# A change to a kernel

A Trainium2 kernel in Tile. Each change is traced through the code before it is run; then its result is given, and at the end why.

## The inputs

From the reference program:

~~~python
D_MODEL = 1024
BATCH = 1
SEQ = 256
DEPTH = 2
D_FF = 2816
NORM_EPS = 1e-5
CONV_W = 3
HEAD_SIZE = 64
N_HEADS = D_MODEL // HEAD_SIZE
D_DECAY_LORA = 64
D_AAA_LORA = 64
D_MV_LORA = 32
D_GATE_LORA = 160
GN_EPS = 64e-5
N_MIX = 6
N_CONV = (DEPTH + 1) // 2
N_RWKV = DEPTH // 2
N_VRES = max(N_RWKV - 1, 0)
kernel_name = "hybrid_shortconv_rwkv7_macaron"
_drawn_inputs = setup_inputs
def setup_inputs(seed: int = 0) -> dict:
    key = jax.random.key(seed)
    ks = iter(jax.random.split(key, 40))
    nrm = lambda shape, scale: jax.random.normal(next(ks), shape, jnp.float32) * scale
    uni = lambda shape, lo, hi: jax.random.uniform(next(ks), shape, jnp.float32, lo, hi)
    D, F, H, N = D_MODEL, D_FF, N_HEADS, HEAD_SIZE
    R = N_RWKV
    return {
        "x": nrm((BATCH, SEQ, D), 1.0),
        "norm_g": 1.0 + nrm((DEPTH, 3, D), 0.02),
        "final_g": 1.0 + nrm((D,), 0.02),
        "ffn_w_gu": nrm((DEPTH, 2, D, 2 * F), D ** -0.5),
        "ffn_w_d": nrm((DEPTH, 2, F, D), F ** -0.5),
        "conv_w_in": nrm((N_CONV, D, 3 * D), D ** -0.5),
        "conv_w": nrm((N_CONV, CONV_W, D), CONV_W ** -0.5),
        "conv_w_out": nrm((N_CONV, D, D), D ** -0.5),
        "rwkv_mu": uni((R, N_MIX, D), 0.0, 1.0),
        "rwkv_w_rkv": nrm((R, 3, D, D), D ** -0.5),
        "rwkv_w0": uni((R, D), -5.0, 1.0),
        "rwkv_w1": nrm((R, D, D_DECAY_LORA), D ** -0.5),
        "rwkv_w2": nrm((R, D_DECAY_LORA, D), 0.1 * D_DECAY_LORA ** -0.5),
        "rwkv_a0": nrm((R, D), 0.1),
        "rwkv_a1": nrm((R, D, D_AAA_LORA), D ** -0.5),
        "rwkv_a2": nrm((R, D_AAA_LORA, D), 0.1 * D_AAA_LORA ** -0.5),
        "rwkv_g1": nrm((R, D, D_GATE_LORA), D ** -0.5),
        "rwkv_g2": nrm((R, D_GATE_LORA, D), D_GATE_LORA ** -0.5),
        "rwkv_k_k": 0.85 + nrm((R, D), 0.02),
        "rwkv_k_a": 1.0 + nrm((R, D), 0.02),
        "rwkv_r_k": nrm((R, H, N), 0.1),
        "rwkv_ln_w": 1.0 + nrm((R, D), 0.02),
        "rwkv_ln_b": nrm((R, D), 0.02),
        "rwkv_w_o": nrm((R, D, D), D ** -0.5),
        "rwkv_v0": 1.0 + nrm((N_VRES, D), 0.1),
        "rwkv_v1": nrm((N_VRES, D, D_MV_LORA), D ** -0.5),
        "rwkv_v2": nrm((N_VRES, D_MV_LORA, D), 0.1 * D_MV_LORA ** -0.5),
    }
def setup_inputs(seed=0):
    import zlib
    import numpy as np
    out = dict(_drawn_inputs(seed))
    spreads = {}
    factors = {'final_g': 21.532,
     'rwkv_w1': 8.0,
     'rwkv_w2': 8.0,
     'rwkv_a0': 2.925,
     'rwkv_a1': 4.096,
     'rwkv_a2': 3.281,
     'rwkv_k_k': 200.0,
     'rwkv_k_a': 6.442,
     'rwkv_ln_w': 58.918,
     'rwkv_ln_b': 61.254}
    for name, (base, spread) in spreads.items():
        noise = np.random.default_rng([zlib.crc32(name.encode()), seed]).standard_normal(out[name].shape)
        drawn = base * np.exp(spread * noise) if base else spread * noise
        out[name] = __import__('jax').numpy.asarray(drawn.astype(out[name].dtype))
    for name, factor in factors.items():
        out[name] = (out[name] * factor).astype(out[name].dtype)
    return out
~~~

## The kernel

This version passes the check below. Parts that the changes do not touch are left out, as marked.

~~~python
from collections import deque
from contextlib import ExitStack, contextmanager, nullcontext
from types import SimpleNamespace
import concourse.bass as bass
import concourse.tile as tile
from concourse import mybir
from concourse._compat import with_exitstack
from concourse.masks import make_identity
F32 = mybir.dt.float32
F32R = mybir.dt.float32r
AF = mybir.ActivationFunctionType
ALU = mybir.AluOpType
AX = mybir.AxisListType
T = 256
D = 1024
F = 2816
H = 16
KT = D // 128
FT = F // 128
KAPPA = 0.6065306597126334
class Trunk:
    def __init__(self, ctx, tc, bufs):
        self.tc, self.nc = tc, tc.nc
        nc = tc.nc
        self.const = ctx.enter_context(tc.tile_pool(name="const", bufs=1))
        self.rwp = ctx.enter_context(tc.tile_pool(name="rwp", bufs=1))
        self.front = ctx.enter_context(tc.tile_pool(name="front", bufs=1))
# ... lines 28 to 34 stand in the diff
        self.x = self.const.tile([128, 2, D], F32, name="x")
        self.nhalf = self.fixed_cols(8)
        nc.gpsimd.memset(self.nhalf, -0.5)
    def load(self, dst, src):
        return self.tc.keep_in_program_order(self.nc.sync.dma_start(dst, src))
    def mm(self, out, lhsT, rhs):
        self.tc.keep_in_program_order(self.nc.tensor.matmul(out, lhsT, rhs, start=True, stop=True))
    def tp(self, out, in_):
        self.tc.keep_in_program_order(self.nc.tensor.transpose(out=out, in_=in_, identity=self.ident))
    def fixed_cols(self, n):
        c0 = self.fixed_used
        self.fixed_used += n
        return self.fixed[:, c0:c0 + n]
    @contextmanager
    def wide_weights(self):
        with self.tc.tile_pool(name="wp", bufs=1, reuse_waits="tile") as self.wp:
            yield
    @contextmanager
    def banks(self, **bufs):
        with self.tc.tile_pool(name="ps", bufs=1, space=bass.MemoryType.PSUM, reuse_waits="tile") as ps:
            self.ps, self.bank_bufs = ps, bufs
            self.mm_tags = deque(bufs)
            yield
    def bank(self, tag, name=None):
        return self.ps.tile([128, 512], F32, tag=tag, name=name or tag, bufs=self.bank_bufs[tag])
    def mm_bank(self, name):
        self.mm_tags.rotate(-1)
        return self.bank(self.mm_tags[-1], name)
    def tr_bank(self, name):
        return self.trp.tile([128, 512], F32, tag="tr", name=name, bufs=2)
    def weights(self, src, shape, name, between=()):
        nc = self.nc
        raw = self.wp.tile(shape, F32, tag="raw", name="raw_" + name, bufs=self.raw_bufs)
        hi = self.wp.tile(shape, F32R, tag="whi", name="hi_" + name, bufs=self.hi_bufs)
        lo = self.wp.tile(shape, F32R, tag="wlo", name="lo_" + name, bufs=self.lo_bufs)
        n = shape[1] // (len(between) + 1)
        for i in range(len(between) + 1):
            ks = slice(i * n, i * n + n)
            if isinstance(src, tuple):
                self.load(raw[:, ks, 0], src[0][:, ks])
                self.load(raw[:, ks, 1], src[1][:, ks])
            else:
                self.load(raw[:, ks], src[:, ks])
            if i < len(between):
                between[i]()
            nc.scalar.copy(hi[:, ks], raw[:, ks])
            nc.vector.tensor_tensor(lo[:, ks], raw[:, ks], hi[:, ks].bitcast(F32), ALU.subtract)
        return hi, lo
    def product(self, out, xh, xl, wh, wl, start, stop, keep=lambda z: z):
        mm = self.nc.tensor.matmul
        keep(mm(out, xh, wh, start=start, stop=False))
        keep(mm(out, xh, wl, start=False, stop=False))
        keep(mm(out, xl, wh, start=False, stop=stop))
    def split(self, hi, lo, src, keep=lambda z: z):
        keep(self.nc.scalar.copy(hi, src))
        keep(self.nc.vector.tensor_tensor(lo, src, hi.bitcast(F32), ALU.subtract))
    def wide(self, shape, name, tag="xg", bufs=3):
        return self.front.tile(shape, F32, name=name, tag=tag, bufs=bufs)
    def bcast_row(self, row, name):
        g = self.wide([128, D], name, "g", 2)
        for h in range(2):
            hs = slice(h * 512, h * 512 + 512)
            self.load(g[:, hs], row[hs].partition_broadcast(128))
        return g
    def halves(self, t):
        nc, pool = self.nc, self.front
        junk = self.wide([128, D], "junk")
# ... lines 102 to 113 left out
    def norm_T(self, g_row, first=None):
# ... lines 115 to 119 left out
        def step(t, h):
# ... lines 121 to 125 left out
            def post():
                pt = self.tr_bank(f"xT{t}{h}")
# ... lines 128 to 171 left out
    def project_out(self, ah, al, kt, w, alpha, groups, step, out, kc=2):
# ... lines 173 to 176 left out
        for n in groups:
            ws = [self.weights(w[(k0 + kc * i) * 128:(k0 + kc * i + kc) * 128, :].rearrange("(k p) n -> p k n", p=128),
                               [128, kc, D], "o") for i in range(n)]
            last = k0 + kc * n == kt
# ... lines 181 to 204 left out
    def ffn_weights(self, w_gu, c=0, kh=0, between=()):
        wv = w_gu.rearrange("(k p) f -> p k f", p=128)
        return self.weights(tuple(wv[:, 4 * kh:4 * kh + 4, u * F + c * 256:u * F + c * 256 + 256] for u in range(2)),
                            [128, 4, 2, 256], "gu", between)
    def conv_weights(self, w_in, c=0, kh=0):
        wv = w_in.rearrange("(k p) f -> p k f", p=128)[:, 4 * kh:4 * kh + 4]
# ... lines 211 to 223 left out
        for kh in range(2):
# ... lines 225 to 233 left out
    def ffn(self, normed, w_gu, w_d, follow):
        nc, tc = self.nc, self.tc
        with tc.tile_pool(name="ffn", bufs=1, side="right", reuse_waits="tile") as pool, \
# ... lines 237 to 242 left out
            for c in range(FT // 2):
                ps = (normed.ps if normed.ps and c == 0 else
                      self.inner(normed, "gu", lambda c, kh: self.ffn_weights(w_gu, c, kh), c))
                pt = self.tr_bank("aT").rearrange("p (j t) -> p j t", j=2)
# ... lines 247 to 260 left out
    def conv(self, normed, w_in, cw, w_out, follow):
        nc, tc = self.nc, self.tc
        with tc.tile_pool(name="conv", bufs=1, reuse_waits="tile") as pool, self.banks(mm=6):
# ... lines 264 to 268 left out
            for c in range(4):
                ps = project(c)
                pt = self.tr_bank("zT").rearrange("p (j t) -> p j t", j=2)
                for t in range(2):
# ... lines 273 to 276 left out
                    for j in range(2):
                        nc.tensor.transpose(out=pt[:, j, t * 128:t * 128 + 128], in_=z[:, j * 128:(j + 1) * 128],
                                            identity=self.ident)
                for j in range(2):
                    k = 2 * c + j
                    nc.vector.tensor_scalar(cT[:, k], pt[:, j], cw[:, 2, k:k + 1], None, op0=ALU.mult)
                    nc.vector.scalar_tensor_tensor(cT[:, k, 1:], pt[:, j, :T - 1], cw[:, 1, k:k + 1], cT[:, k, 1:],
                                                   ALU.mult, ALU.add)
                    nc.vector.scalar_tensor_tensor(cT[:, k, 2:], pt[:, j, :T - 2], cw[:, 0, k:k + 1], cT[:, k, 2:],
                                                   ALU.mult, ALU.add)
            for c in range(2):
                ps = project(4 + c)
                b = pool.tile([128, 2, 512], F32, name="b", tag="b", bufs=2)
                for t in range(2):
                    nc.scalar.activation(b[:, t], ps[t], AF.Copy, scale=rstd[t])
                for i in range(2):
                    pt = self.tr_bank("bT").rearrange("p (j t) -> p j t", j=2)
                    for t in range(2):
                        for j in range(2):
                            jj = 2 * i + j
                            nc.tensor.transpose(out=pt[:, j, t * 128:t * 128 + 128],
                                                in_=b[:, t, jj * 128:jj * 128 + 128], identity=self.ident)
                    ks = slice(4 * c + 2 * i, 4 * c + 2 * i + 2)
                    u = pool.tile([128, 2, T], F32, name="u", tag="u", bufs=2)
                    nc.vector.tensor_tensor(u, pt, cT[:, ks], ALU.mult)
# ... lines 302 to 305 left out
    def channel_vectors(self, rows, src_list):
        nc = self.nc
        v = self.const.tile([rows, 128], F32, name="cvec")
        r0 = 0
        for src in src_list:
            s = src.rearrange("m (k p) -> (m k) p", p=128)
            self.load(v[r0:r0 + s.shape[0]], s)
            r0 += s.shape[0]
        pt = self.tr_bank("cvT")
        nc.tensor.transpose(out=pt[:, :rows], in_=v, identity=self.ident[:rows, :rows])
        vT = self.fixed_cols(rows)
        nc.vector.tensor_copy(vT, pt[:, :rows])
        return vT
    def wkv_constants(self):
        nc = self.nc
        sel = nc.gpsimd.affine_select
        def tri(op):
            m = self.fixed_cols(64)
            nc.gpsimd.memset(m, 1.0)
            for e in range(2):
                r = slice(64 * e, 64 * e + 64)
                sel(out=m[r], in_=m[r], pattern=[[1, 64]], base=0, channel_multiplier=-1, compare_op=op, fill=0.0)
            return m
        self.masks = self.fixed[:, self.fixed_used:self.fixed_used + 128]
        self.strict = tri(ALU.is_gt)
        self.incl = tri(ALU.is_ge)
        self.lev = {}
        for l in (1, 2, 4, 8, 16):
            self.lev[l] = m = self.fixed_cols(64)
            nc.gpsimd.memset(m, 0.0)
            for e in range(2):
                r = slice(64 * e, 64 * e + 64)
                v = m[r].rearrange("p (b h r) -> p b h r", h=2, r=l)[:, :, 0]
                nc.gpsimd.memset(v, 1.0)
                nb = 32 // l
                sel(out=v, in_=v, pattern=[[-2 * l, nb], [0, l]], base=-l, channel_multiplier=1,
                    compare_op=ALU.is_ge, fill=0.0)
                sel(out=v, in_=v, pattern=[[2 * l, nb], [0, l]], base=2 * l - 1, channel_multiplier=-1,
                    compare_op=ALU.is_ge, fill=0.0)
                sel(out=m[r], in_=m[r], pattern=[[-1, 64]], base=0, channel_multiplier=1,
# ... lines 346 to 351 stand in the diff
            r = slice(64 * e, 64 * e + 64)
            nc.gpsimd.tensor_copy(self.cum[r, r], self.incl[r])
    def wkv_static(self, pool):
        nc = self.nc
        self.xfix, self.p32 = [], []
        for i in range(2):
            xfix = pool.tile([128, 4, 64], F32, name=f"xfix{i}")
            p32 = pool.tile([128, 4, 64], F32, name=f"p32{i}")
            for z in (xfix, p32):
                for e in range(2):
                    r = slice(64 * e, 64 * e + 64)
                    nc.gpsimd.tensor_copy(z[r], self.ident[r, r].unsqueeze(1).broadcast_to([64, 4, 64]))
            self.xfix.append(xfix)
            self.p32.append(p32)
# ... lines 366 to 438 stand in the diff
    def wkv_chunk(self, pool, u, c, first, nxt, y):
        nc = self.nc
        ar, bkt, br, tt, hvu, pc = u["ar"], u["bkt"], u["br"], u["tt"], u["hvu"][c], u["pc"][:, :, c]
        if first:
            for e in range(2):
                nc.gpsimd.memset(hvu[64 * e:64 * e + 64, :, e], 0.0)
        ps = self.bank("ch").rearrange("p (i q m) -> p i q m", i=4, q=2)
        both = [(p, e, slice(64 * e, 64 * e + 64), slice(64 - 64 * e, 128 - 64 * e)) for p in range(2) for e in range(2)]
        halves = both[0:2]
        for p, e, re, ro in both:
# ... lines 449 to 454 stand in the diff
            hp = pool.tile([128, 2, 64], F32, name="hp", bufs=1)
            for _, e, re, ro in halves:
                nc.gpsimd.tensor_tensor(hp[re], hvu[re, :, e], pc[re].unsqueeze(2).broadcast_to([64, 2, 64]), ALU.mult)
# ... lines 458 to 463 stand in the diff
            nc.scalar.copy(self.tokens(y, c, e), ps[ro, 2])
        yield
        if nxt is not None:
            for p, e, re, ro in both:
# ... lines 468 to 473 stand in the diff
                    nc.vector.tensor_scalar(nxt[re, p, e], ps[re, 3, p], pc[re, p:p + 1], None, op0=ALU.mult)
                else:
                    nc.vector.scalar_tensor_tensor(nxt[re, p, e], ps[re, 3, p], pc[re, p:p + 1], hp[re, p], ALU.mult,
                                                   ALU.add)
        for _, e, re, ro in halves:
# ... lines 479 to 495 stand in the diff
        out = []
        for k0 in range(0, KT, 4):
            w = self.rwp.tile([128, 4, 128], F32, tag="raw", name="wa1", bufs=4)
            for i, src in enumerate((w1, a1)):
                self.load(w[:, :, 64 * i:64 * i + 64],
                          src[k0 * 128:k0 * 128 + 512].rearrange("(k p) n -> p k n", p=128))
            prev = self.rwp.tile([128, 4, 128], F32, tag="whi", name="wprev", bufs=5)
            here = self.rwp.tile([128, 4, 128], F32, tag="wlo", name="where", bufs=5)
            for i in range(2):
                for k in range(4):
                    cs = slice(64 * i, 64 * i + 64)
                    nc.gpsimd.tensor_scalar(prev[:, k, cs], w[:, k, cs], mu[:, 3 + i, k0 + k:k0 + k + 1], None,
                                            op0=ALU.mult)
            nc.gpsimd.tensor_tensor(here, w, prev, ALU.subtract)
            out.append((here, prev))
        return out
    def rwkv(self, normed, mu, wa1, prm, follow, w_gu, ctx):
        nc, tc = self.nc, self.tc
        with tc.tile_pool(name="rwkv", bufs=1, side="right", reuse_waits="tile") as cp:
            xs = {n: [cp.tile([128, KT, T], F32R, name=f"x{n}{p}") for p in "hl"] for n in "rv"}
            xs["k"] = [self.front.tile([128, KT, T], F32R, name="x" + p) for p in "hl"]
# ... lines 517 to 530 stand in the diff
            lora = []
            for n in "wa":
                lT = cp.tile([65, T], F32, name=n + "T")
                nc.vector.memset(lT[64:65], 1.0)
                o = cp.tile([65, D], F32, name=n + "2")
                lora.append((lT, o))
            krv = {}
            def project(q, n, bank, keep=lambda z: z):
                w = prm["w_rkv"]["rkv".index(n)]
                xh, xl = xs[n]
                at = {}
                def run(k0, ws):
                    if k0 == 0:
                        at["ps"] = self.bank(bank).rearrange("p (t n) -> p t n", t=2)
                    (wh, wl), = ws
                    for t in range(2):
                        ts = slice(t * 128, t * 128 + 128)
                        for k in range(k0, k0 + 2):
                            self.product(at["ps"][:, t], xh[:, k, ts], xl[:, k, ts], wh[:, k - k0], wl[:, k - k0],
                                         k == 0 and t == 0, k == KT - 1 and t == 1, keep)
                    if k0 == KT - 2:
                        krv[q, n] = cp.tile([128, 2, 256], F32, name="p" + n, bufs=3 if n == "v" else 2)
                        nc.scalar.copy(krv[q, n], at["ps"])
                return [([w[k0 * 128:k0 * 128 + 256, q * 256:q * 256 + 256]], lambda ws, k0=k0: run(k0, ws))
                        for k0 in range(0, KT, 2)]
            with tc.tile_pool(name="rwkvA", bufs=1, reuse_waits="tile") as pool, self.banks(mm=6):
                P = [p for q in (1, 2, 3) for n in "krv" for p in project(q, n, "pj", self.tc.keep_in_program_order)]
                loaded = {}
                def ahead():
                    for i in range(4):
                        loaded[i] = [self.narrow(P[i][0][0], "n")]
                self.rwkv_inputs(pool, normed.xn, mu, wa1, prm, xs, lora, gT, project, row_loads, ahead)
                with tc.issue_after(self.last_rs.ins):
                    self.wkv_static(cp)
            first = []
            def first_weights():
                wv = w_gu.rearrange("(k p) f -> p k f", p=128)
                for kh in range(2):
                    hi, lo = (cp.tile([128, 4, 2, 256], F32R, name=f"w{kh}{p}", tag=f"x{'rv'[kh]}{p}") for p in "hl")
# ... lines 570 to 578 stand in the diff
                                      first_weights(), first)
        return out
    def rwkv_inputs(self, pool, xn, mu, wa1, prm, xs, lora, gT, project, row_loads, ahead):
        nc = self.nc
        hT = pool.tile([128, KT, T + 1], F32, name="hT")
        nc.vector.memset(hT[:, :, 0:1], 0.0)
        wa = self.mm_bank("wa")
        for t in range(2):
            for h in range(2):
                pt = self.tr_bank("hT")
                for j in range(4):
                    nc.tensor.transpose(out=pt[:, j * 128:(j + 1) * 128],
                                        in_=xn[t][:, h * 512 + j * 128:h * 512 + (j + 1) * 128], identity=self.ident)
                nc.scalar.copy(hT[:, 4 * h:4 * h + 4, 1 + t * 128:129 + t * 128],
                               pt.rearrange("p (k t) -> p k t", k=4))
            for k in range(KT):
                for i, w in enumerate(wa1[k // 4]):
# ... lines 596 to 599 left out
        nc.scalar.copy(lora[1][0][0:64], wa[64:128, 0:T])
        h0 = hT[:, :, 1:T + 1]
        xx = pool.tile([128, KT, T], F32, name="xx")
        for t in range(2):
            ts = slice(t * 128, t * 128 + 128)
            nc.vector.tensor_tensor(xx[:, :, ts], hT[:, :, ts], h0[:, :, ts], ALU.subtract)
        def mix(i, k0, n):
            m = pool.tile([128, n, T], F32, name="xs", bufs=3)
            for k in range(k0, k0 + n):
                nc.vector.scalar_tensor_tensor(m[:, k - k0], xx[:, k], mu[:, i, k:k + 1], h0[:, k],
                                               ALU.mult, ALU.add)
# ... lines 611 to 615 left out
        def lora_in(i, w, outs):
            n = w.shape[1]
            ws = pool.tile([128, KT, n], F32, name=f"l{i}")
            self.load(ws, w.rearrange("(k p) n -> p k n", p=128))
            ps = [self.mm_bank("l") for _ in outs]
# ... lines 621 to 630 left out
            for z, o in zip(ps, outs):
                self.tc.keep_in_program_order(nc.scalar.activation(o, z[:o.shape[0], 0:T], AF.Tanh, scale=0.5))
                nc.vector.tensor_scalar(o, o, 0.5, 0.5, op0=ALU.mult, op1=ALU.add)
        mix_split(1, "k")
        for src, run in project(0, "k", "mm"):
            run([self.narrow(z, "k", True) for z in src])
        for i, n in enumerate("wa"):
            self.load(lora[i][1][0:64], prm[n + "2"])
            self.load(lora[i][1][64:65], prm[n + "0"])
        row_loads()
        mix_split(0, "r")
        for src, run in project(0, "r", "mm"):
            run([self.narrow(z, "r", True) for z in src])
        mix_split(2, "v")
        for src, run in project(0, "v", "mm"):
            run([self.narrow(z, "v", True) for z in src])
        lora_in(5, prm["g1"], [gT[:, 0], gT[0:32, 1]])
        for j in range(1, 4):
            nc.gpsimd.tensor_copy(gT[32 * j:32 * j + 32, 1], gT[0:32, 1])
    def rwkv_heads(self, pool, prm, krv, lora, gT, g2, rows, row_tile, P, loaded, follow,
                   first_weights, first):
        nc = self.nc
        tt = nc.vector.tensor_tensor
        hd = lambda z: z.rearrange("p (h j) -> p h j", j=64)
        bc = lambda z: z.unsqueeze(2).broadcast_to([128, 4, 64])
        T2 = lambda name, b=1: pool.tile([128, 256], F32, name=name, bufs=b)
        s4 = lambda name, b=2: pool.tile([128, 4], F32, name=name, bufs=b)
        us, o = [], {}
        keep = self.tc.keep_in_program_order
# ... lines 660 to 667 stand in the diff
            P, iP, PP, kk, b, am, rt = (T2(i) for i in ("P", "iP", "PP", "kk", "b", "am", "rt"))
            sa = pool.tile([128, 2, 256], F32, name="sa")
# ... lines 670 to 694 stand in the diff
            nc.vector.scalar_tensor_tensor(am, a, 1.0, rows[q, "k_a"], ALU.subtract, ALU.mult)
            nc.vector.scalar_tensor_tensor(am, am, 1.0, k, ALU.add, ALU.mult)
# ... lines 697 to 720 stand in the diff
            u["y"] = T2("y", 2)
            for c in range(2):
                nxt = u["hvu"][1] if c == 0 else us[n + 1]["hvu"][0] if n % 2 == 0 else None
                yield from self.wkv_chunk(pool, u, c, n % 2 == 0 and c == 0, nxt, u["y"])
        def finish(n):
            q, t = divmod(n, 2)
            ts, cs = slice(t * 128, t * 128 + 128), slice(q * 256, q * 256 + 256)
            u, v, y = us[n], krv[q, "v"][:, t], us[n]["y"]
            s1, s2, rn = s4("s1"), s4("s2"), s4("rn4b")
            bv = T2("bv")
# ... lines 731 to 742 stand in the diff
            qs = slice(32 * q, 32 * q + 32)
            keep(nc.tensor.matmul(gp, gT[:, 0, ts], g2[0][:, cs], start=True, stop=False))
            keep(nc.tensor.matmul(gp, gT[qs, 1, ts], g2[1][qs], start=False, stop=True))
            tt(hd(y), hd(y), bc(rn), ALU.mult)
# ... lines 747 to 752 stand in the diff
            pt = self.bank("fin", "oT").rearrange("p (k t) -> p k t", k=4)[:, 0:2]
            for j in range(2):
                self.tp(pt[:, j], y[:, j * 128:(j + 1) * 128])
            self.split(o[q][0][:, :, ts], o[q][1][:, :, ts], pt)
            yield
        def out_steps(q, order, banks=("pj",), step=None):
            ws = {}
            def run(t, h, new):
                if new:
                    ws[h] = new
                ts, hs = slice(t * 128, t * 128 + 128), slice(h * 512, h * 512 + 512)
                ps = self.bank(banks[h % len(banks)])
                oh, ol = o[q]
                for n, (wh, wl) in enumerate(ws[h]):
                    for j in range(2):
                        self.product(ps[:, n * 256:n * 256 + 256], oh[:, j, ts], ol[:, j, ts], wh[:, j], wl[:, j],
                                     j + n == 0, j + n == 2, keep)
                tt(self.x[:, t, hs], self.x[:, t, hs], ps, ALU.add)
                if step:
                    posts.append(step(t, h))
            src = lambda h: [prm["w_o"][q * 256:q * 256 + 256, n * 256:n * 256 + 256] for n in (2 * h, 2 * h + 1)]
            return [(src(h) if t == 0 else [], lambda new, t=t, h=h: run(t, h, new)) for t, h in order]
        by_h, by_t = [(0, 0), (1, 0), (0, 1), (1, 1)], [(0, 0), (0, 1), (1, 0), (1, 1)]
        O = [out_steps(q, by_h) for q in range(3)]
        counts = [10, 5, 4, 4, 5, 5, 4, 4, 3, 4]
        step, after = follow()
# ... lines 779 to 825 stand in the diff
        inner(0, 6, 7)
        post()
        post()
        inner(1, 0, 1, 2, 3)
        inner(1, 4, 5, 6, 7)
        self.mm_tags = deque(("ch", "fin", "pj", "pj", "G", "xr"))
        return after
@with_exitstack
def trunk_kernel(ctx: ExitStack, tc: tile.TileContext, x, norm_g, final_g, ffn_w_gu, ffn_w_d, conv_w_in, conv_w,
                 conv_w_out, mu, w_rkv, w0, w1, w2, a0, a1, a2, g1, g2, k_k, k_a, r_k, ln_w, ln_b, w_o, out):
    k = Trunk(ctx, tc, (3, 3, 3))
    fw = lambda i, j: lambda: k.ffn_weights(ffn_w_gu[i, j])
    def load_x(t, h):
        hs = slice(h * 512, h * 512 + 512)
        k.load(k.x[:, t, hs], x[0, t * 128:t * 128 + 128, hs])
    load_x(0, 0)
    step, n = k.norm_T(norm_g[0, 0])
    with k.wide_weights():
        step(0, 0)()
        n.ready.append(k.ffn_weights(ffn_w_gu[0, 0], between=(lambda: load_x(0, 1), lambda: load_x(1, 0), lambda: load_x(1, 1))))
# ... lines 846 to 854 left out
    n = k.rwkv(n, cv[:, 0:6], wa1, dict(
        w_rkv=w_rkv[0], w0=w0, w2=w2[0], a0=a0, a2=a2[0], g1=g1[0], g2=g2[0],
        k_k=k_k[0], k_a=k_a[0], r_k=r_k[0].rearrange("h j -> (h j)"), ln_w=ln_w[0], ln_b=ln_b[0], w_o=w_o[0]),
# ... lines 858 to 863 left out
def kernel(**inputs):
    import numpy as np
    import concourse.bacc as bacc
    from concourse.bass_utils import run_bass_kernel_spmd
    nc = bacc.Bacc("TRN2", target_bir_lowering=False, num_devices=1)
    arrays, args = {}, []
    for name in _INS:
        a = np.ascontiguousarray(inputs[name])
        arrays[f"in_{name}_dram"] = a
        args.append(nc.dram_tensor(f"in_{name}_dram", a.shape, mybir.dt.from_np(a.dtype), kind="ExternalInput").ap())
    args.append(nc.dram_tensor("out_0_dram", (1, T, D), F32, kind="ExternalOutput").ap())
# ... lines 875 to 878 left out
~~~

## The check

Each version is built for the chip and then run in the instruction-level simulator with its race detector on. The run must end, and the outputs must be finite and agree with the reference within bounds. A version can fail by a data race, a semaphore race, a deadlock, NaN or inf, wrong values, a read of memory that it has not written, or a refusal by the build. The simulator fills memory that was never written with NaN and refuses most reads of bytes that still belong to an earlier tile. Tile gives a tile its slot at its first write; tiles of one tag take their slots in the order in which the code first writes them, while other ready work may be reordered; a deadlock over slots is found when the kernel is built.

## Change 1, to the kernel above

~~~diff
--- before.py
+++ after.py
@@ -28,7 +28,7 @@
         self.trp = ctx.enter_context(tc.tile_pool(name="trp", bufs=2, space=bass.MemoryType.PSUM))
         self.turn = False
         self.raw_bufs, self.hi_bufs, self.lo_bufs = bufs
-        self.fixed = self.const.tile([128, 914], F32, name="fixed")
+        self.fixed = self.const.tile([128, 1426], F32, name="fixed")
         self.fixed_used = 0
         self.ident = self.fixed_cols(128)
         make_identity(nc, self.ident)
@@ -346,6 +346,13 @@
                     compare_op=ALU.not_equal, fill=1.0)
         self.lev1T = self.fixed_cols(64)
         nc.vector.transpose(self.lev1T, self.lev[1])
+        self.lev2 = {}
+        for l in (2, 4, 8, 16):
+            self.lev2[l] = m = self.fixed_cols(128).rearrange("p (e m) -> p e m", e=2)
+            nc.gpsimd.memset(m, 0.0)
+            for e in range(2):
+                r = slice(64 * e, 64 * e + 64)
+                nc.gpsimd.tensor_copy(m[r, e], self.lev[l][r])
         self.cum = self.fixed_cols(128)
         nc.gpsimd.memset(self.cum, 0.0)
         for e in range(2):
@@ -366,73 +373,52 @@
     @staticmethod
     def tokens(z, c, e):
         return z[64 * c:64 * c + 64].rearrange("p (q e j) -> p q e j", e=2, j=64)[:, :, e]
-    def wkv_products(self, pool, u, par, at, bt, kt, rt):
-        nc = self.nc
-        x0 = self.xfix[par]
-        ar = u["ar"] = pool.tile([128, 2, 2, 2, 2, 64], F32, name="ar", bufs=3)
-        bkt = u["bkt"] = pool.tile([128, 2, 2, 2, 64], F32, name="bkt", bufs=3)
-        br = u["br"] = pool.tile([128, 2, 2, 64], F32, name="br", bufs=3)
-        bk = pool.tile([128, 2, 2, 2, 64], F32, name="bk")
-        for i, pair in enumerate(((at, rt), (bt, kt))):
-            pt = self.tr_bank("wT").rearrange("p (i q t) -> p i q t", i=2, q=2)
-            for j, src in enumerate(pair):
-                for p in range(2):
-                    self.tp(pt[:, j, p], src[:, p * 128:p * 128 + 128])
-            pv = pt.rearrange("p i q (c s) -> p i c q s", c=2)
-            for j in range(2):
-                for e in range(2):
-                    r = slice(64 * e, 64 * e + 64)
-                    nc.scalar.copy(ar[r, :, :, e, j] if i == 0 else bk[r, :, :, j ^ e], pv[r, j])
-            yield
-        f = lambda z: z.rearrange("p c q t -> p (c q) t")
-        for e in range(2):
-            re, ro = slice(64 * e, 64 * e + 64), slice(64 - 64 * e, 128 - 64 * e)
-            g = (self.tr_bank("G1") if e else self.bank("G")).rearrange("p (c q s t) -> p c q s t", c=2, q=2, s=2)
-            for c in range(2):
-                for p in range(2):
-                    self.mm(g[:, c, p], bk[re, c, p], ar[re, c, p, e])
-            by4 = lambda m, n=64: m.unsqueeze(1).broadcast_to([64, 4, n])
-            nc.vector.copy_predicated(x0[re], by4(self.strict[re]).bitcast(mybir.dt.uint32), f(g[re, :, :, 0]))
-            nc.vector.tensor_tensor(ar[ro, :, :, e].rearrange("p c q s t -> p (c q) (s t)"),
-                                    g[ro].rearrange("p c q s t -> p (c q) (s t)"), by4(self.masks[ro], 128), ALU.mult)
-            nc.vector.tensor_tensor(f(br[re]), f(g[re, :, :, 1]), by4(self.incl[re]), ALU.mult)
-            if e:
-                for c in range(2):
-                    for e in range(2):
-                        re, ro = slice(64 * e, 64 * e + 64), slice(64 - 64 * e, 128 - 64 * e)
-                        nc.scalar.copy(bkt[re, c, :, e], self.tokens(bt, c, e))
-                        nc.scalar.copy(bkt[ro, c, :, e], self.tokens(kt, c, e))
-        yield
     def wkv_inverse(self, pool, u, par):
         nc = self.nc
         x0, p32 = self.xfix[par], self.p32[par]
         all4 = lambda m: m.unsqueeze(1).broadcast_to([128, 4, 64])
-        for l in (1, 2, 4, 8, 16, 32):
+        src = None
+        def ready(l):
             old = x0 if l == 1 else src[:, :, 1]
+            xr = pool.tile([128, 4, 2, 64], F32, name=f"xr{par}", bufs=1) if l > 1 else None
+            if l > 2:
+                n = 2 if l < 32 else 1
+                nc.scalar.copy(xr[:, :, 0:n], src[:, :, 0:n])
+            elif l == 2:
+                nc.gpsimd.tensor_tensor(xr[:, :, 0], x0, all4(self.lev1T), ALU.mult)
+                nc.scalar.copy(xr[:, :, 1], src[:, :, 1])
             if l < 32:
                 pb = pool.tile([128, 4, 64], F32, name=f"pb{par}", bufs=1)
                 nc.vector.transpose(pb, old)
-                nc.vector.tensor_tensor(pb, pb, all4(self.lev[l]), ALU.mult)
+                if l == 1:
+                    nc.vector.tensor_tensor(pb, pb, all4(self.lev[l]), ALU.mult)
+                else:
+                    pd = pool.tile([128, 4, 2, 64], F32, name=f"pd{par}", bufs=1)
+                    nc.vector.tensor_tensor(pd, pb.unsqueeze(2).broadcast_to([128, 4, 2, 64]),
+                                            self.lev2[l].unsqueeze(1).broadcast_to([128, 4, 2, 64]), ALU.mult)
+                    pb = pd
             else:
                 pb = p32
                 for e in range(2):
                     lo, hi = slice(64 * e, 64 * e + 32), slice(64 * e + 32, 64 * e + 64)
                     nc.vector.transpose(pb[hi, :, 0:32], old[lo, :, 32:64])
+            return pb, xr
+        pb, xr = ready(1)
+        for l in (1, 2, 4, 8, 16, 32):
             i0, i1 = 0 if l > 1 else 1, 2 if l < 32 else 1
-            if l > 1:
-                xr = pool.tile([128, 4, 2, 64], F32, name=f"xr{par}", bufs=1)
-                if l == 2:
-                    nc.gpsimd.tensor_tensor(xr[:, :, 0], x0, all4(self.lev1T), ALU.mult)
-                    nc.scalar.copy(xr[:, :, 1], src[:, :, 1])
-                else:
-                    nc.scalar.copy(xr[:, :, 0:i1], src[:, :, 0:i1])
             src = self.bank("xr").rearrange("p (q i m) -> p q i m", q=4, i=2)
             for q in range(4):
+                if 1 < l < 32:
+                    self.mm(src[:, q], pb[:, q].rearrange("p e m -> p (e m)"), xr[:, q])
+                    continue
                 for e in range(2):
                     re = slice(64 * e, 64 * e + 64)
                     rhs = x0[re, q].unsqueeze(1) if l == 1 else xr[re, q, 0:i1]
                     self.mm(src[re, q, i0:i1], pb[re, q], rhs)
-            if l == 32:
+            yield
+            if l < 32:
+                pb, xr = ready(2 * l)
+            else:
                 u["tt"] = pool.tile([128, 2, 2, 64], F32, name="tt", bufs=2)
                 nc.scalar.copy(u["tt"].rearrange("p c q m -> p (c q) m"), src[:, :, 0])
             yield
@@ -449,6 +435,7 @@
             self.mm(ps[re, 0, p], ar[:, c, p, e, 0], hvu[:, p, e])
         for p, e, re, ro in both:
             self.mm(ps[ro, 2, p], ar[:, c, p, e, 1], hvu[:, p, e])
+        yield
         rc = pool.tile([128, 2, 64], F32, name="rc", bufs=1)
         nc.scalar.copy(rc, ps[:, 0])
         if nxt is not None and not first:
@@ -458,6 +445,7 @@
         yield
         for p, e, re, ro in both:
             self.mm(ps[re, 1, p], tt[re, c, p], rc[re, p])
+        yield
         for _, e, re, ro in halves:
             (nc.vector.tensor_copy, nc.scalar.copy)[e](hvu[re, :, e], ps[re, 1])
         for _, e, re, ro in halves:
@@ -468,6 +456,7 @@
                 self.mm(ps[re, 3, p], bkt[:, c, p, e], hvu[:, p, e])
         for p, e, re, ro in both:
             self.mm(ps[ro, 0, p], br[re, c, p], hvu[re, p, e])
+        yield
         if nxt is not None:
             for p, e, re, ro in both:
                 if first:
@@ -479,17 +468,21 @@
             yv = self.tokens(y, c, e)
             nc.vector.tensor_tensor(yv, ps[ro, 0], yv, ALU.add)
         yield
-    def narrow_split(self, src, name, hi, lo, either=False):
-        nc = self.nc
+    def narrow_load(self, src, name):
         raw = self.rwp.tile([128, 2, 256], F32, tag="raw", name="raw_" + name, bufs=4)
         self.load(raw, src)
+        return raw
+    def narrow_split(self, raw, hi, lo, either=False):
+        nc = self.nc
         nc.scalar.copy(hi, raw)
         self.turn = either and not self.turn
         (nc.vector if self.turn else nc.gpsimd).tensor_tensor(lo, raw, hi.bitcast(F32), ALU.subtract)
+    def narrow_parts(self, name):
+        return [self.rwp.tile([128, 2, 256], F32R, tag=tag, name=p + name, bufs=5)
+                for tag, p in (("whi", "hi_"), ("wlo", "lo_"))]
     def narrow(self, src, name, either=False):
-        hi, lo = (self.rwp.tile([128, 2, 256], F32R, tag=tag, name=p + name, bufs=5)
-                  for tag, p in (("whi", "hi_"), ("wlo", "lo_")))
-        self.narrow_split(src.rearrange("(k p) n -> p k n", p=128), name, hi, lo, either)
+        hi, lo = self.narrow_parts(name)
+        self.narrow_split(self.narrow_load(src.rearrange("(k p) n -> p k n", p=128), name), hi, lo, either)
         return hi, lo
     def mixed_lora(self, mu, w1, a1):
         nc = self.nc
@@ -517,14 +510,14 @@
             gT = cp.tile([128, 2, T], F32, name="gT")
             g2 = self.wide([128, D], "g2a", "g", 2), cp.tile([128, 256], F32, name="g2b")
             rows = {}
-            def row_tile(q):
-                for names in (("k_k", "k_a", "r_k"), ("ln_w", "ln_b")):
-                    tl = self.wide([128, len(names), 256], "rows")
-                    for i, n in enumerate(names):
-                        self.load(tl[:, i], prm[n][q * 256:q * 256 + 256].partition_broadcast(128))
-                        rows[q, n] = tl[:, i]
+            def row_tile(q, *names):
+                tl = self.wide([128, len(names), 256], "rows")
+                for i, n in enumerate(names):
+                    self.load(tl[:, i], prm[n][q * 256:q * 256 + 256].partition_broadcast(128))
+                    rows[q, n] = tl[:, i]
             def row_loads():
-                row_tile(0)
+                row_tile(0, "k_k", "k_a", "r_k")
+                row_tile(0, "ln_w", "ln_b")
                 self.load(g2[0], prm["g2"][0:128])
                 for j in range(4):
                     self.load(g2[1][32 * j:32 * j + 32], prm["g2"][128:160, 256 * j:256 * j + 256])
@@ -570,9 +563,7 @@
                     first.append((hi, lo))
                     for k in (0, 2):
                         for u in range(2):
-                            self.narrow_split(wv[:, 4 * kh + k:4 * kh + k + 2, u * F:u * F + 256], "f",
-                                              hi[:, k:k + 2, u], lo[:, k:k + 2, u])
-                            yield
+                            yield wv[:, 4 * kh + k:4 * kh + k + 2, u * F:u * F + 256], hi[:, k:k + 2, u], lo[:, k:k + 2, u]
             ctx.enter_context(self.banks(G=1, xr=1, ch=1, fin=1, pj=2))
             with tc.tile_pool(name="rwkvB", bufs=1, reuse_waits="tile") as pool:
                 out = self.rwkv_heads(pool, prm, krv, lora, gT, g2, rows, row_tile, P, loaded, follow,
@@ -660,8 +651,6 @@
         def front(n):
             q, t = divmod(n, 2)
             ts, cs = slice(t * 128, t * 128 + 128), slice(q * 256, q * 256 + 256)
-            if t == 0 and q > 0:
-                row_tile(q)
             u = dict(bon=s4("bon", 4), hvu=[])
             us.append(u)
             k, r = (krv[q, i][:, t] for i in "kr")
@@ -670,25 +659,44 @@
             z = self.tr_bank("z").rearrange("p (i n) -> p i n", i=2)
             for i, (lT, w2) in enumerate(lora):
                 self.mm(z[:, i], lT[:, ts], w2[:, cs])
+            nc.gpsimd.tensor_tensor(kk, k, rows[q, "k_k"], ALU.mult)
             nc.scalar.activation(sa, z, AF.Tanh, scale=0.5)
+            yield
             nc.vector.tensor_scalar(sa, sa, 0.5, 0.5, op0=ALU.mult, op1=ALU.add)
             s, a = sa[:, 0], sa[:, 1]
-            tt(kk, k, rows[q, "k_k"], ALU.mult)
             nc.scalar.activation(b, kk, AF.Square)
+            yield
+            cp = self.tr_bank("cum")
+            self.mm(cp[:, 0:256], self.cum, s)
             ss, rn = s4("ss4"), s4("rn4")
             nc.vector.tensor_reduce(ss, hd(b), AX.X, ALU.add)
             nc.vector.tensor_scalar(ss, ss, 1e-24, None, op0=ALU.max)
             nc.gpsimd.tensor_tensor(rn, ss, self.nhalf[:, 0:4], ALU.pow)
-            yield
-            cp = self.tr_bank("cum")
-            self.mm(cp[:, 0:256], self.cum, s)
             nc.scalar.activation(P, cp[:, 0:256], AF.Exp, scale=-KAPPA)
             tt(PP, cp[:, 0:256], s, ALU.subtract)
+            nc.scalar.activation(iP, cp[:, 0:256], AF.Exp, scale=KAPPA)
+            yield
             nc.scalar.activation(PP, PP, AF.Exp, scale=-KAPPA)
-            nc.scalar.activation(iP, cp[:, 0:256], AF.Exp, scale=KAPPA)
             tt(rt, r, P, ALU.mult)
             tt(hd(kk), hd(kk), bc(rn), ALU.mult)
+            yield
             nc.vector.scalar_tensor_tensor(PP, kk, -1.0, PP, ALU.mult, ALU.mult)
+            x0 = self.xfix[n % 2]
+            ar = u["ar"] = pool.tile([128, 2, 2, 2, 2, 64], F32, name="ar", bufs=3)
+            bkt = u["bkt"] = pool.tile([128, 2, 2, 2, 64], F32, name="bkt", bufs=3)
+            br = u["br"] = pool.tile([128, 2, 2, 64], F32, name="br", bufs=3)
+            bk = pool.tile([128, 2, 2, 2, 64], F32, name="bk")
+            def transposed(pair, put):
+                pt = self.tr_bank("wT").rearrange("p (i q t) -> p i q t", i=2, q=2)
+                for j, src in enumerate(pair):
+                    for p in range(2):
+                        self.tp(pt[:, j, p], src[:, p * 128:p * 128 + 128])
+                pv = pt.rearrange("p i q (c s) -> p i c q s", c=2)
+                for j in range(2):
+                    for e in range(2):
+                        re = slice(64 * e, 64 * e + 64)
+                        nc.scalar.copy(put(re, e, j), pv[re, j])
+            transposed((PP, rt), lambda re, e, j: ar[re, :, :, e, j])
             yield
             tt(b, kk, a, ALU.mult)
             tt(b, b, iP, ALU.mult)
@@ -697,24 +705,44 @@
             tt(iP, am, iP, ALU.mult)
             nc.gpsimd.tensor_tensor(am, r, am, ALU.mult)
             nc.gpsimd.tensor_tensor(am, am, rows[q, "r_k"], ALU.mult)
-            nc.vector.tensor_reduce(u["bon"], hd(am), AX.X, ALU.add)
-            yield from self.wkv_products(pool, u, n % 2, PP, b, iP, rt)
+            yield
+            transposed((b, iP), lambda re, e, j: bk[re, :, :, j ^ e])
+            yield
+            yield
+            f = lambda z: z.rearrange("p c q t -> p (c q) t")
+            by4 = lambda m, n=64: m.unsqueeze(1).broadcast_to([64, 4, n])
+            for e in range(2):
+                re, ro = slice(64 * e, 64 * e + 64), slice(64 - 64 * e, 128 - 64 * e)
+                g = (self.tr_bank("G1") if e else self.bank("G")).rearrange("p (c q s t) -> p c q s t", c=2, q=2, s=2)
+                for c in range(2):
+                    for p in range(2):
+                        self.mm(g[:, c, p], bk[re, c, p], ar[re, c, p, e])
+                nc.vector.copy_predicated(x0[re], by4(self.strict[re]).bitcast(mybir.dt.uint32), f(g[re, :, :, 0]))
+                if e == 0:
+                    yield
+                nc.vector.tensor_tensor(ar[ro, :, :, e].rearrange("p c q s t -> p (c q) (s t)"),
+                                        g[ro].rearrange("p c q s t -> p (c q) (s t)"), by4(self.masks[ro], 128), ALU.mult)
+                nc.vector.tensor_tensor(f(br[re]), f(g[re, :, :, 1]), by4(self.incl[re]), ALU.mult)
+                for c in range(2):
+                    nc.scalar.copy(bkt[re, c, :, e], self.tokens(b, c, e))
+                    nc.scalar.copy(bkt[ro, c, :, e], self.tokens(iP, c, e))
+                yield
             cp = self.bank("fin", "PT")[:, 0:256]
             for p in range(2):
                 self.tp(cp[:, p * 128:p * 128 + 128], P[:, p * 128:p * 128 + 128])
             u["pc"] = s4("pc", 3).rearrange("p (q c) -> p q c", q=2)
             nc.scalar.copy(u["pc"], cp.rearrange("p (q c s) -> p q c s", q=2, c=2)[:, :, :, 63])
+            nc.vector.tensor_reduce(u["bon"], hd(am), AX.X, ALU.add)
             yield
         def inverse(n):
             q, t = divmod(n, 2)
             for i, _ in enumerate(self.wkv_inverse(pool, us[n], n % 2)):
-                if i == 2:
-                    v = krv[q, "v"][:, t]
-                    for c in range(2):
-                        h = pool.tile([128, 2, 2, 64], F32, name="hvu", bufs=6)
-                        for e in range(2):
-                            nc.scalar.copy(h[64 - 64 * e:128 - 64 * e, :, e], self.tokens(v, c, e))
-                        us[n]["hvu"].append(h)
+                if i in (5, 7):
+                    c = i // 2 - 2
+                    h = pool.tile([128, 2, 2, 64], F32, name="hvu", bufs=6)
+                    for e in range(2):
+                        nc.scalar.copy(h[64 - 64 * e:128 - 64 * e, :, e], self.tokens(krv[q, "v"][:, t], c, e))
+                    us[n]["hvu"].append(h)
                 yield
         def chain(n):
             u = us[n]
@@ -731,12 +759,16 @@
             nc.vector.tensor_reduce(s1, hd(y), AX.X, ALU.add)
             nc.vector.tensor_scalar(s1, s1, 1.0 / 64, None, op0=ALU.mult)
             tt(hd(y), hd(y), bc(s1), ALU.subtract)
+            yield
             nc.scalar.activation(bv, y, AF.Square)
+            yield
             nc.vector.tensor_reduce(s2, hd(bv), AX.X, ALU.add)
             nc.vector.tensor_scalar(s2, s2, 1.0 / 64, 64e-5, op0=ALU.mult, op1=ALU.add)
             nc.gpsimd.tensor_tensor(rn, s2, self.nhalf[:, 0:4], ALU.pow)
             nc.gpsimd.tensor_tensor(hd(bv), hd(v), bc(u["bon"]), ALU.mult)
             nc.gpsimd.tensor_tensor(bv, bv, rows[q, "ln_b"], ALU.add)
+            yield
+            yield
             yield
             yield
             gp = self.bank("fin", "g")[:, 0:256]
@@ -747,6 +779,7 @@
             tt(y, y, rows[q, "ln_w"], ALU.mult)
             tt(y, y, bv, ALU.add)
             tt(y, y, gp, ALU.mult)
+            yield
             yield
             if t == 0:
                 o[q] = [pool.tile([128, 2, T], F32R, name="o" + p, bufs=2) for p in "hl"]
@@ -779,47 +812,65 @@
         posts = deque()
         tail = out_steps(3, by_t, step=step)
         todo = deque(P + O[0] + O[1] + O[2] + tail)
-        sources = deque((i, z) for i, (src, _) in enumerate(todo) for z in src if i >= len(loaded))
+        rows_of = lambda z: z.rearrange("(k p) n -> p k n", p=128)
+        sources = deque((i, rows_of(z), None, None) for i, (src, _) in enumerate(todo) for z in src if i >= len(loaded))
         done = [0, len(loaded)]
-        def feed():
-            while sources and done[1] < 4:
-                i, z = sources.popleft()
-                loaded.setdefault(i, []).append(self.narrow(z, "n"))
-                done[1] += 1
+        raws = deque()
+        def feed(beat):
+            while raws and raws[0][0] < beat and (raws[0][3] is not None or done[1] < 4):
+                _, i, raw, hi, lo = raws.popleft()
+                if hi is None:
+                    hi, lo = self.narrow_parts("n")
+                    loaded.setdefault(i, []).append((hi, lo))
+                    done[1] += 1
+                self.narrow_split(raw, hi, lo)
+            while len(raws) < 4 and sources:
+                i, src, hi, lo = sources.popleft()
+                raws.append((beat, i, self.narrow_load(src, "n"), hi, lo))
+                if i == len(P) + 2 and hi is None:
+                    sources.extendleft(reversed([(i, *z) for z in first_weights]))
         def filler():
             i = done[0]
             src, run = todo.popleft()
             run(loaded.pop(i, []))
             done[0] += 1
             done[1] -= len(src)
-            feed()
-        for n in range(-2, 8):
-            parts = [inverse(n + 1) if 0 <= n + 1 < 8 else None, chain(n) if 0 <= n < 8 else None,
-                     front(n + 2) if n + 2 < 8 else None, finish(n - 1) if 0 <= n - 1 < 8 else None]
-            fill = counts[n + 2]
-            for beat in range(6):
-                for p in parts:
-                    if p is not None:
-                        next(p, None)
-                for _ in range((beat + 1) * fill // 6 - beat * fill // 6):
-                    filler()
-                if n == 6 or n == 5 and beat > 1:
-                    next(first_weights, None)
+        every = lambda n, fill: range((n + 1) * fill // 6 - n * fill // 6)
+        feed(-13)
+        with self.tc.manual_schedule(engines={mybir.EngineType.Activation, mybir.EngineType.DVE}):
+            for n in range(-2, 8):
+                inv, ch, fr, fi = (g if 0 <= m < 8 else iter(())
+                                   for m, g in ((n + 1, inverse(n + 1)), (n, chain(n)), (n + 2, front(n + 2)),
+                                                (n - 1, finish(n - 1))))
+                for beat in range(6):
+                    for g in (inv, ch, inv, ch, fr, fi, fr, fi):
+                        next(g, None)
+                    for _ in every(beat, counts[n + 2]):
+                        filler()
+                    feed(6 * n + beat)
+                if n % 2 and -1 <= n < 5:
+                    row_tile((n + 3) // 2, "k_k", "k_a", "r_k")
+                if n % 2 == 0 and n > 0:
+                    row_tile(n // 2, "ln_w", "ln_b")
         after.ps = [self.bank(tag, f"gu{t}") for t, tag in enumerate(("G", "xr"))]
         def inner(t, *ks):
             self.inner_part(after, after.ps[t], first[ks[0] // 4], t, ks, keep)
         post = lambda: posts.popleft()()
         last = finish(7)
-        next(last)
+        for _ in range(3):
+            next(last)
+        while sources or raws:
+            feed(99)
         while len(todo) > 2:
             filler()
-        next(last)
-        next(last)
+        for _ in range(4):
+            next(last)
         post()
         post()
         inner(0, 0, 1)
         inner(0, 2, 3)
-        next(last)
+        for _ in range(2):
+            next(last)
         inner(0, 4, 5)
         filler()
         filler()
~~~

### Trace

1. Hunks in order.
 - `fixed` grows from 914 to 1426 columns; `lev2` adds four 128-column masks, written on GpSimd.
 - `wkv_products` goes; its body moves into `front`. `wkv_inverse` gains `pd{par}`, uses one 128-row matmul per `q` for l = 2 to 16, and yields 12 times.
 - `wkv_chunk` gets three more yields.
 - `narrow_split` is cut into `narrow_load` (tag `raw`, 4) and the split, and `narrow_parts` (tags `whi`/`wlo`, 5) is cut out of `narrow`.
 - `row_tile(q, *names)` loads one tile (tag `xg`, 3). `first_weights` yields sources.
 - `front` and `finish` get new yields, and `front` a new order.
 - `feed(beat)` keeps a `raws` queue. The loop runs under `manual_schedule(engines={Activation, DVE})`. The tail gets new `next(last)` counts.

2. Columns: `lev2` takes 4 × 128 = 512, and 914 + 512 = 1426. `m[r, e]` is written after the memset of the whole mask, so `pd` reads no unwritten bytes. Space grows by 2 KiB (`fixed`) and 4 KiB (`pd0`, `pd1`); the total cannot be formed from the printed lines.

3. Does the block-diagonal matmul compute the same product? `pd[p, e, m]` is zero where p is outside half e, so output row 64e + m sums only its own half, as the old per-`e` matmul did. `xr[:, q]` is fully written: at l = 2 part 0 comes from GpSimd and part 1 from `src[:, :, 1]`; at l = 4, 8, 16 `n = 2`. l = 32 keeps the old form with `xr[re, q, 0:1]`. Values agree.

4. Yield counts. Inverse: two per level, 12. Chain: 6 per chunk, 12. Front: z, sa, cum, PP, first `transposed`, b, second `transposed`, an empty one, G, rest of e = 0, e = 1, PT: 12. Finish: 9. Each beat calls each generator twice, so 12 calls drain all four. The tail calls 3 + 4 + 2 = 9, with `gp` in the seventh and the `o` split in the ninth; the first two tail items read only t = 0, written by `finish(6)`.

5. Is `us[n + 1]["hvu"][0]` there when the chain takes it? It is appended in the sixth inverse call (i = 5, beat 2). The chain evaluates it in its seventh call (beat 3). It exists.

6. Row tiles on three `xg` slots: k0, ln0, k1 (n = -1), k2 (n = 1), ln1 (n = 2), k3 (n = 3), ln2 (n = 4), ln3 (n = 6). k2 follows `front(1)` in n = -1, ln1 follows `finish(1)` in n = 2, k3 follows `front(3)` in n = 1. Each load follows the last reader of the slot it reuses and precedes its own reader.

7. Now `feed` with ACT in program order. `len(P)` = 3 × 3 × 4 = 36. Item 36 is `O[0]` (t0, h0) with two pieces 36a, 36b; item 37 is (t1, h0) with none, reusing `ws[0]`; item 38 brings 38a, 38b. In steady state each filler of one piece allows one split, and four raws wait. After 33 items (end of n = 3), pieces through 36a are split; `raws` holds 36b, 38a, f0, f1, since popping 38a put the eight `first_weights` sources in front of 38b.

8. n = 4 has `counts[6]` = 4, so fillers fall in beats 1, 2, 4, 5: items 33, 34, 35, 36.
 - Beat 1: split 36b; load f2.
 - Beat 2: split 38a, f0, f1, f2; load f3 to f6.
 - Beat 3: split f3 to f6; load f7, 38b, 40a, 40b with stamp 27.
 - Beat 4: item 35; split f7, 38b; `done[1]` = 4.
 - Beat 5: item 36, `done[1]` = 2; stamp 27 < 29, so 40a and 40b are both split.

9. Question: f4 in beat 3 first writes the slot of `xv`, which item 35 still reads in beat 4. Does ACT stall for ever? PE work ahead of item 35 in beat 4 is inverse step 9 (l = 16, `xr` copied in step 8), chain step 9 (`rc` copied in step 8), G (`bk` copied in step 7), and the oT transposes (y finished by DVE in step 7). All their ACT and DVE inputs precede f4, and the `lo` subtract runs on GpSimd because `either` is False. Item 35 is reached and ACT resumes. A stall only.

10. The same question for 40b in beat 5. `whi` has five slots. Item 35's tile is free; held are 36a, 36b (item 37 still reads them through `ws[h]`), 38a, 38b, and 40a as fifth. 40b is the sixth, so its first write, `nc.scalar.copy(hi, raw)`, must wait for item 37 to release 36a or 36b. The guard `done[1] < 4` does not count the pair held in `ws`: `done[1] -= len(src)` ran at item 36.

11. Where is item 37? n = 5 has `counts[7]` = 4 and its first filler at the end of beat 1. Ahead of it on PE: in beat 0, `inverse(6)` step 1 issues l = 1 and chain step 1 its products. Step 2 is `ready(2)` with `nc.scalar.copy(xr[:, :, 1], src[:, :, 1])`, and chain step 2 copies `rc`, both on ACT after the copy of 40b. In beat 1, inverse step 3 is `self.mm(src[:, q], ..., xr[:, q])`, kept in program order, and reads that `xr`. Item 37's products carry `keep` too, so they stay behind it.

12. The cycle: ACT's copy for 40b waits for PE's item 37; item 37 follows the l = 2 matmul of `inverse(6)`; that matmul waits for the ACT copy of `xr`; that copy follows 40b's in ACT program order under `manual_schedule`. Before the change the ACT copy for a sixth tile could be passed by other ready ACT work, so the same surplus only delayed. Here nothing lets `xr` pass.

13. Another place: `o[2]` is first written in n = 5 beat 4, before item 39 reads `o[0]`. Between them PE has no work (front step 10 issues none), so that one would resolve by itself.

14. Weighing: arithmetic, yields, rows and hvu order hold. The fault is the slot cycle at the end of n = 4, fixed by program order on ACT and PE rather than by timing. The body of `manual_schedule` is not printed, but its engine list and name mean program order on ACT. The forecast is a deadlock over the `whi` slots, found when the kernel is built.

Verdict before the run: it deadlocks (chance of passing: 12 in 100).

### Result

The version deadlocked.

~~~text
DeadlockException: Deadlock detected!
Tile hi_n_7524 (needed by I-7526, InstTensorCopy from kernel.py::477) is waiting for a slot of tag 'whi' of pool 'rwp' (bufs=5); all of that tag's slots are held by hi_n_7144, hi_n_7260, hi_n_7327, hi_n_7455, hi_n_7520.
Tile raw_n_7530 (needed by I-7531, InstDMACopy from kernel.py::39) is waiting for a slot of tag 'raw' of pool 'rwp' (bufs=4); all of that tag's slots are held by raw_n_7403, raw_n_7459, raw_n_7461, raw_n_7528.
If the tiles on a line above must be live at the same time, raise bufs= for their tag or give some of them another tag.
  line 926, in kernel: with tile.TileContext(nc, schedule_with_timeline_sim=True) as tc:
~~~

## Trying a fix

Step 10 found it: `hi_n_7524` is 40b, and 7144, 7260, 7327, 7455, 7520 are 36a, 36b, 38a, 38b, 40a. The `raw` line follows, since 7403 waits for that split. The count in `filler` must keep each w_o pair until its last reader runs.

~~~diff
--- before.py
+++ after.py
@@ -835,5 +835,5 @@
             run(loaded.pop(i, []))
             done[0] += 1
-            done[1] -= len(src)
+            done[1] -= len(src) if i < len(P) else 0 if src else 2
         every = lambda n, fill: range((n + 1) * fill // 6 - n * fill // 6)
         feed(-13)
~~~

Items 37, 39 and onward now free two pieces each, so at most four of five slots are live, and every split waits only for readers already issued. Pieces 40, 42, 44, 46, 48 and 49 are split at or before the beat preceding their item; raws is empty after n = 7, so the `feed(99)` loop ends. The risk is another cycle, or wrong values, in the later beats or the left-out norm steps of the tail. Chance of passing: 82 in 100.

The patched version passed the check.

The run confirms that no slot cycle is left and that values agree; the patched version was not run on a chip. The patch cures the fault. It gives up splitting 40a and 40b before item 37, and delays the later w_o pairs in the same way. The forecast's "at most four of five slots are live" holds for the count in code order only: with four pieces counted, the fifth slot can take a new split while an issued reader has not yet released its tile. Of the later items, 48 and 49 bring pieces and free none; their pairs are freed at items 50 and 51. The forecast's "every split waits only for readers already issued" is false: f4, split in beat 3 of n = 4, waits for item 35, issued in beat 4. That stall resolves. The printed code shows no other place to mend.

## Why change 1 failed

The rule comes from the code and the message: under a fixed Activation order, a split must find a slot whose last reader was issued before it, or one whose reader does not depend on Activation work behind the split. `whi` has five slots, and a guard that drops a pair still held in `ws` can break that, as it did here for 40b. The kernel before the change had the same guard and subtraction; it had no `manual_schedule`, so other ready Activation work could go first.

On a chip. The build stops while the instructions are being ordered, so no program exists and nothing reaches a chip.

The trace in hindsight. The forecast before the run was right. Step 10 decided it, with step 8's counts; steps 11 and 12 closed the cycle.

Step 12 rested on the unprinted body of `manual_schedule`; the deadlock supports its reading of Activation order. The stall of step 9 is not named in the message; it remains in the patched version and resolves there, as does step 13's wait on `o[2]`. Step 2's open space total did not stop the patched version.

To carry over. When a change fixes an engine's program order, recount the live tiles of each tag at every prefetch: a tile keeps its slot until its last reader has finished, including one kept in a side table such as `ws`. The prefetch guard must count it until that reader is issued, unless `bufs=` for the tag is raised to hold it as well or the reader can be shown not to depend on work behind the waiting write.
